# Pacing of the bias-row loads before the sparse-attention mixer, and reordering of the scalar and vector streams in the feed-forward stages

A Trainium2 kernel in raw Bass, reviewed for correctness before it was run.

## The reference

~~~python
import math
import jax, jax.numpy as jnp
from jax import lax
import numpy as np
D_MODEL = 1024
BATCH = 1
SEQ = 512
DEPTH = 2
EPS = 1e-6
D_FF = 2816
GLA_HEADS = 4
GLA_DK = 128
GLA_DV = 256
GLA_GATE_RANK = 16
GLA_GATE_TAU = 16.0
GLA_CHUNK = 64
GLA_QK = GLA_HEADS * GLA_DK
GLA_V = GLA_HEADS * GLA_DV
SSD_HEADS = 16
SSD_HEADDIM = 64
SSD_STATE = 128
SSD_GROUPS = 2
SSD_CONV = 4
SSD_CHUNK = 128
SSD_INNER = SSD_HEADS * SSD_HEADDIM
SSD_BC = SSD_GROUPS * SSD_STATE
SSD_CONV_CH = SSD_INNER + 2 * SSD_BC
HY_IN_SIZES = (GLA_QK, GLA_QK, GLA_V, GLA_V, GLA_GATE_RANK, SSD_INNER, SSD_CONV_CH, SSD_HEADS)
HY_IN_WIDTH = 2 * GLA_QK + 2 * GLA_V + GLA_GATE_RANK + SSD_INNER + SSD_CONV_CH + SSD_HEADS
MIX_WIDTH = GLA_V + SSD_INNER
DSA_HEADS = 16
DSA_Q_RANK = 256
DSA_LATENT = 128
DSA_VDIM = 64
IDX_HEADS = 16
IDX_DIM = 64
TOPK_MAX = 256
Q_BLOCK = 128
REL_BUCKETS = 32
REL_MAX_DIST = 128
kernel_name = 'hybrid_gla_ssd_dsa_macaron'
def rmsnorm(x, g):
    xf = x.astype(jnp.float32)
    y = xf * lax.rsqrt(jnp.mean(xf * xf, axis=-1, keepdims=True) + EPS)
    return (y * g.astype(jnp.float32)).astype(x.dtype)
def layernorm(x, g, b):
    xf = x.astype(jnp.float32)
    mu = jnp.mean(xf, axis=-1, keepdims=True)
    var = jnp.mean(jnp.square(xf - mu), axis=-1, keepdims=True)
    y = (xf - mu) * lax.rsqrt(var + EPS)
    return (y * g.astype(jnp.float32) + b.astype(jnp.float32)).astype(x.dtype)
def swiglu(h, wg, wu, wd):
    return (jax.nn.silu(h @ wg) * (h @ wu)) @ wd
def split_cols(t, sizes):
    idx = np.cumsum(np.array(sizes))[:-1].tolist()
    return jnp.split(t, idx, axis=-1)
def to_chunks(t, c):
    b, s = t.shape[0], t.shape[1]
    return jnp.moveaxis(t.reshape(b, s // c, c, *t.shape[2:]), 1, 0)
def from_chunks(t):
    t = jnp.moveaxis(t, 0, 1)
    return t.reshape(t.shape[0], t.shape[1] * t.shape[2], *t.shape[3:])
def causal_depthwise_conv(x, w, b):
    k, ch = w.shape
    y = lax.conv_general_dilated(x, w.reshape(k, 1, ch).astype(x.dtype), window_strides=(1,),
                                 padding=[(k - 1, 0)], dimension_numbers=('NWC', 'WIO', 'NWC'),
                                 feature_group_count=ch)
    return y + b.astype(x.dtype)
def gla_chunked(q, k, v, log_a):
    bsz, _, h, dk = q.shape
    dv = v.shape[-1]
    c = GLA_CHUNK
    mask = jnp.tril(jnp.ones((c, c), dtype=bool))[None, :, :, None, None]
    def step(state, inp):
        qc, kc, vc, gc = [t.astype(jnp.float32) for t in inp]
        b = jnp.cumsum(gc, axis=1)
        o_inter = jnp.einsum('bihk,bhkv->bihv', qc * jnp.exp(b), state)
        diff = b[:, :, None] - b[:, None]
        decay = jnp.exp(jnp.where(mask, diff, -jnp.inf))
        attn = jnp.einsum('bijhk,bjhk->bijh', qc[:, :, None] * decay, kc)
        o_intra = jnp.einsum('bijh,bjhv->bihv', attn, vc)
        b_last = b[:, -1]
        k_dec = kc * jnp.exp(b_last[:, None] - b)
        state = state * jnp.exp(b_last)[..., None] + jnp.einsum('bjhk,bjhv->bhkv', k_dec, vc)
        return state, o_inter + o_intra
    state0 = jnp.zeros((bsz, h, dk, dv), jnp.float32)
    _, o = lax.scan(step, state0, (to_chunks(q, c), to_chunks(k, c), to_chunks(v, c), to_chunks(log_a, c)))
    return from_chunks(o).astype(v.dtype)
def ssd_chunked(x, dt, a, bm, cm):
    bsz, _, h, p = x.shape
    n = bm.shape[-1]
    rep = h // bm.shape[2]
    c = SSD_CHUNK
    mask = jnp.tril(jnp.ones((c, c), dtype=bool))[None, :, :, None]
    def step(state, inp):
        xc, dtc, bc, cc = [t.astype(jnp.float32) for t in inp]
        bc = jnp.repeat(bc, rep, axis=2)
        cc = jnp.repeat(cc, rep, axis=2)
        acum = jnp.cumsum(dtc * a.astype(jnp.float32), axis=1)
        diff = acum[:, :, None] - acum[:, None]
        seg = jnp.exp(jnp.where(mask, diff, -jnp.inf))
        xdt = xc * dtc[..., None]
        scores = jnp.einsum('bihn,bjhn->bijh', cc, bc) * seg
        y_intra = jnp.einsum('bijh,bjhp->bihp', scores, xdt)
        y_inter = jnp.einsum('bihn,bhpn->bihp', cc * jnp.exp(acum)[..., None], state)
        a_last = acum[:, -1]
        w = jnp.exp(a_last[:, None] - acum)[..., None]
        state = state * jnp.exp(a_last)[..., None, None] + jnp.einsum('bjhn,bjhp->bhpn', bc * w, xdt)
        return state, y_intra + y_inter
    state0 = jnp.zeros((bsz, h, p, n), jnp.float32)
    _, y = lax.scan(step, state0, (to_chunks(x, c), to_chunks(dt, c), to_chunks(bm, c), to_chunks(cm, c)))
    return from_chunks(y).astype(x.dtype)
def gla_ssd_mixer(h, w_in, gla_w_gate2, gla_b_gate, gla_norm_g, ssd_conv_w, ssd_conv_b,
                  ssd_dt_bias, ssd_a_log, ssd_d, ssd_norm_g, w_out):
    bsz, s, _ = h.shape
    q, k, v, r, g_lr, z, xbc, dt = split_cols(h @ w_in, HY_IN_SIZES)
    q = q.reshape(bsz, s, GLA_HEADS, GLA_DK) * (GLA_DK ** -0.5)
    k = k.reshape(bsz, s, GLA_HEADS, GLA_DK)
    v = v.reshape(bsz, s, GLA_HEADS, GLA_DV)
    log_a = jax.nn.log_sigmoid((g_lr @ gla_w_gate2 + gla_b_gate).astype(jnp.float32)) / GLA_GATE_TAU
    o_gla = gla_chunked(q, k, v, log_a.reshape(bsz, s, GLA_HEADS, GLA_DK))
    o_gla = rmsnorm(o_gla, gla_norm_g.reshape(GLA_HEADS, GLA_DV)).reshape(bsz, s, GLA_V)
    o_gla = o_gla * jax.nn.silu(r)
    xbc = jax.nn.silu(causal_depthwise_conv(xbc, ssd_conv_w, ssd_conv_b))
    xs, bm, cm = split_cols(xbc, (SSD_INNER, SSD_BC, SSD_BC))
    xs = xs.reshape(bsz, s, SSD_HEADS, SSD_HEADDIM)
    dt = jax.nn.softplus((dt + ssd_dt_bias).astype(jnp.float32))
    a = -jnp.exp(ssd_a_log.astype(jnp.float32))
    y = ssd_chunked(xs, dt, a, bm.reshape(bsz, s, SSD_GROUPS, SSD_STATE), cm.reshape(bsz, s, SSD_GROUPS, SSD_STATE))
    y = (y + ssd_d[:, None].astype(y.dtype) * xs).reshape(bsz, s, SSD_INNER) * jax.nn.silu(z)
    y = rmsnorm(y.reshape(bsz, s, SSD_GROUPS, SSD_INNER // SSD_GROUPS),
                ssd_norm_g.reshape(SSD_GROUPS, SSD_INNER // SSD_GROUPS)).reshape(bsz, s, SSD_INNER)
    return jnp.concatenate([o_gla, y], axis=-1) @ w_out
def t5_bucket(rel):
    max_exact = REL_BUCKETS // 2
    relf = jnp.maximum(rel, 1).astype(jnp.float32)
    large = max_exact + (jnp.log(relf / max_exact) / math.log(REL_MAX_DIST / max_exact)
                         * (REL_BUCKETS - max_exact)).astype(jnp.int32)
    large = jnp.minimum(large, REL_BUCKETS - 1)
    return jnp.where(rel < max_exact, rel, large)
def dsa_mixer(h, w_dq, q_norm_g, w_uq, w_dkv, kv_norm_g, w_uv, w_o,
              idx_w_q, idx_w_k, idx_ln_g, idx_ln_b, idx_w_w, rel_bias):
    bsz, s, _ = h.shape
    q_lat = rmsnorm(h @ w_dq, q_norm_g)
    q = (q_lat @ w_uq).reshape(bsz, s, DSA_HEADS, DSA_LATENT)
    kv = rmsnorm(h @ w_dkv, kv_norm_g)
    q_idx = (q_lat @ idx_w_q).reshape(bsz, s, IDX_HEADS, IDX_DIM)
    k_idx = layernorm(h @ idx_w_k, idx_ln_g, idx_ln_b)
    w_idx = (h @ idx_w_w) * (IDX_HEADS ** -0.5 * IDX_DIM ** -0.5)
    topk = min(TOPK_MAX, s // 4)
    nb = s // Q_BLOCK
    key_pos = jnp.arange(s)
    def one_block(inp):
        qb, qib, wb, start = inp
        qpos = start + jnp.arange(Q_BLOCK)
        idx_logits = jnp.einsum('bqhd,bsd->bqhs', qib, k_idx).astype(jnp.float32)
        score = jnp.einsum('bqhs,bqh->bqs', jax.nn.relu(idx_logits), wb.astype(jnp.float32))
        score = jnp.where((key_pos[None, :] <= qpos[:, None])[None], score, -jnp.inf)
        _, sel = lax.top_k(score, topk)
        valid = sel <= qpos[None, :, None]
        kv_sel = jax.vmap(lambda kvb, ib: kvb[ib])(kv, sel)
        logits = jnp.einsum('bqhc,bqkc->bqhk', qb, kv_sel).astype(jnp.float32) * (DSA_LATENT ** -0.5)
        bias = rel_bias[t5_bucket(jnp.maximum(qpos[None, :, None] - sel, 0))]
        logits = logits + jnp.moveaxis(bias, 3, 2).astype(jnp.float32)
        logits = jnp.where(valid[:, :, None, :], logits, -jnp.inf)
        p = jax.nn.softmax(logits, axis=-1).astype(kv.dtype)
        return jnp.einsum('bqhk,bqkc->bqhc', p, kv_sel)
    o_lat = lax.map(one_block, (to_chunks(q, Q_BLOCK), to_chunks(q_idx, Q_BLOCK),
                                to_chunks(w_idx, Q_BLOCK), jnp.arange(nb) * Q_BLOCK))
    o_lat = from_chunks(o_lat)
    o = jnp.einsum('bshc,hcd->bshd', o_lat, w_uv).reshape(bsz, s, DSA_HEADS * DSA_VDIM)
    return o @ w_o
def setup_inputs(seed: int = 0) -> dict:
    key = jax.random.key(seed)
    keys = jax.random.split(key, 64)
    counter = [0]
    def nk():
        counter[0] += 1
        return keys[counter[0] - 1]
    def w(shape, fan_in):
        return jax.random.normal(nk(), shape, jnp.float32) * (fan_in ** -0.5)
    def gain(shape):
        return 1.0 + 0.02 * jax.random.normal(nk(), shape, jnp.float32)
    def small(shape, scale=0.02):
        return scale * jax.random.normal(nk(), shape, jnp.float32)
    ne, no = (DEPTH + 1) // 2, DEPTH // 2
    x = jax.random.normal(nk(), (BATCH, SEQ, D_MODEL), jnp.float32)
    dt0 = jnp.exp(jax.random.uniform(nk(), (ne, SSD_HEADS), jnp.float32, math.log(1e-3), math.log(1e-1)))
    ssd_dt_bias = dt0 + jnp.log(-jnp.expm1(-dt0))
    ssd_a_log = jnp.log(jax.random.uniform(nk(), (ne, SSD_HEADS), jnp.float32, 1.0, 16.0))
    return {
        'x': x,
        'ffn_norm_g': gain((DEPTH, 2, D_MODEL)),
        'ffn_w_gate': w((DEPTH, 2, D_MODEL, D_FF), D_MODEL),
        'ffn_w_up': w((DEPTH, 2, D_MODEL, D_FF), D_MODEL),
        'ffn_w_down': w((DEPTH, 2, D_FF, D_MODEL), D_FF),
        'mix_norm_g': gain((DEPTH, D_MODEL)),
        'hy_w_in': w((ne, D_MODEL, HY_IN_WIDTH), D_MODEL),
        'gla_w_gate2': w((ne, GLA_GATE_RANK, GLA_QK), GLA_GATE_RANK),
        'gla_b_gate': small((ne, GLA_QK), 0.1),
        'gla_norm_g': gain((ne, GLA_V)),
        'ssd_conv_w': w((ne, SSD_CONV, SSD_CONV_CH), SSD_CONV),
        'ssd_conv_b': small((ne, SSD_CONV_CH)),
        'ssd_dt_bias': ssd_dt_bias,
        'ssd_a_log': ssd_a_log,
        'ssd_d': gain((ne, SSD_HEADS)),
        'ssd_norm_g': gain((ne, SSD_INNER)),
        'hy_w_out': w((ne, MIX_WIDTH, D_MODEL), MIX_WIDTH),
        'dsa_w_dq': w((no, D_MODEL, DSA_Q_RANK), D_MODEL),
        'dsa_q_norm_g': gain((no, DSA_Q_RANK)),
        'dsa_w_uq': w((no, DSA_Q_RANK, DSA_HEADS * DSA_LATENT), DSA_Q_RANK),
        'dsa_w_dkv': w((no, D_MODEL, DSA_LATENT), D_MODEL),
        'dsa_kv_norm_g': gain((no, DSA_LATENT)),
        'dsa_w_uv': w((no, DSA_HEADS, DSA_LATENT, DSA_VDIM), DSA_LATENT),
        'dsa_w_o': w((no, DSA_HEADS * DSA_VDIM, D_MODEL), DSA_HEADS * DSA_VDIM),
        'idx_w_q': w((no, DSA_Q_RANK, IDX_HEADS * IDX_DIM), DSA_Q_RANK),
        'idx_w_k': w((no, D_MODEL, IDX_DIM), D_MODEL),
        'idx_ln_g': gain((no, IDX_DIM)),
        'idx_ln_b': small((no, IDX_DIM)),
        'idx_w_w': w((no, D_MODEL, IDX_HEADS), D_MODEL),
        'rel_bias': small((REL_BUCKETS, DSA_HEADS), 0.5),
        'final_norm_g': gain((D_MODEL,)),
    }
def reference(x, ffn_norm_g, ffn_w_gate, ffn_w_up, ffn_w_down, mix_norm_g,
              hy_w_in, gla_w_gate2, gla_b_gate, gla_norm_g, ssd_conv_w, ssd_conv_b,
              ssd_dt_bias, ssd_a_log, ssd_d, ssd_norm_g, hy_w_out,
              dsa_w_dq, dsa_q_norm_g, dsa_w_uq, dsa_w_dkv, dsa_kv_norm_g, dsa_w_uv, dsa_w_o,
              idx_w_q, idx_w_k, idx_ln_g, idx_ln_b, idx_w_w, rel_bias, final_norm_g):
    for layer in range(DEPTH):
        h = rmsnorm(x, ffn_norm_g[layer, 0])
        x = x + 0.5 * swiglu(h, ffn_w_gate[layer, 0], ffn_w_up[layer, 0], ffn_w_down[layer, 0])
        h = rmsnorm(x, mix_norm_g[layer])
        i = layer // 2
        if layer % 2 == 0:
            x = x + gla_ssd_mixer(h, hy_w_in[i], gla_w_gate2[i], gla_b_gate[i], gla_norm_g[i],
                                  ssd_conv_w[i], ssd_conv_b[i], ssd_dt_bias[i], ssd_a_log[i],
                                  ssd_d[i], ssd_norm_g[i], hy_w_out[i])
        else:
            x = x + dsa_mixer(h, dsa_w_dq[i], dsa_q_norm_g[i], dsa_w_uq[i], dsa_w_dkv[i],
                              dsa_kv_norm_g[i], dsa_w_uv[i], dsa_w_o[i], idx_w_q[i], idx_w_k[i],
                              idx_ln_g[i], idx_ln_b[i], idx_w_w[i], rel_bias)
        h = rmsnorm(x, ffn_norm_g[layer, 1])
        x = x + 0.5 * swiglu(h, ffn_w_gate[layer, 1], ffn_w_up[layer, 1], ffn_w_down[layer, 1])
    return rmsnorm(x, final_norm_g)
_drawn_inputs = setup_inputs
def setup_inputs(seed=0):
    import zlib
    import numpy as np
    out = dict(_drawn_inputs(seed))
    spreads = {}
    factors = {'ffn_norm_g': 2.902,
     'gla_b_gate': 2.834,
     'gla_norm_g': 5.303,
     'ssd_conv_b': 2.781,
     'ssd_d': 3.588,
     'ssd_norm_g': 3.74,
     'dsa_q_norm_g': 5.105,
     'dsa_kv_norm_g': 8.0,
     'idx_ln_g': 5.681,
     'idx_ln_b': 6.356,
     'final_norm_g': 2.773}
    for name, (base, spread) in spreads.items():
        noise = np.random.default_rng([zlib.crc32(name.encode()), seed]).standard_normal(out[name].shape)
        drawn = base * np.exp(spread * noise) if base else spread * noise
        out[name] = __import__('jax').numpy.asarray(drawn.astype(out[name].dtype))
    for name, factor in factors.items():
        out[name] = (out[name] * factor).astype(out[name].dtype)
    return out
~~~

## The kernel before

This version passed the check below.

Parts that the change does not touch are left out, as marked.

~~~python
from contextlib import ExitStack
import concourse.bass as bass
from concourse import mybir
F32 = mybir.dt.float32
F32R = mybir.dt.float32r
I32 = mybir.dt.int32
I8 = mybir.dt.int8
ALU = mybir.AluOpType
ACT = mybir.ActivationFunctionType
KB = 1024
P = 128
TOK = 512
D = 1024
KT = D // P
TT = TOK // P
HALF = [slice(0, TOK // 2), slice(TOK // 2, TOK)]
D_FF = 2816
FT = D_FF // P
EPS = 1e-6
GH, GDK, GDV, GRANK, GTAU = 4, 128, 256, 16, 16.0
GVT = GH * GDV // P
SH, SHD, SN, SG, TAPS = 16, 64, 128, 2, 4
SI = SH * SHD
XT = (SI + 2 * SG * SN) // P
HY_Q, HY_K, HY_V = 0, GH * GDK, 2 * GH * GDK
HY_R = HY_V + GH * GDV
HY_G = HY_R + GH * GDV
HY_Z = HY_G + GRANK
HY_XBC = HY_Z + SI
HY_DT = HY_XBC + XT * P
DT0 = 64
LEVELS, FAR, NEAR = 7, 2, 32
AH, AL, AV, AQR = 16, 128, 64, 256
IH, IDIM, TOPK = 16, 64, min(256, TOK // 4)
REL_BUCKETS, REL_MAX_DIST = 32, 128
LINE = TOK + P
LAG, RING = 4, 8
SKEW = 16
EARLY = TT * AH - 8
MASKED, TAKEN = -1e30, -3e38
SLOTS = 4
UC = KT * P
HC = UC // 2
PHASES = ((0, 4), (4, 4), (8, 4), (12, 4), (16, 6))
PLAIN = 4
BB, BA, BC = 0, 2, 6
STAGES = ["ffn0", "mix0", "ffn1", "ffn2", "mix1", "ffn3"]
def build_program(nc, a, out):
    ctx = ExitStack()
    with ctx:
        def sb(name, shape, dt=F32):
            return ctx.enter_context(nc.sbuf_tensor(name, shape, dt))
        def sem(name):
            return ctx.enter_context(nc.semaphore(name))
# ... lines 55 to 68 left out
        ps = ctx.enter_context(nc.psum_tensor("ps", [P, 8, 512], F32))
        ARENA = 99 * KB + 768
# ... lines 71 to 107 left out
        NEAR_BANK = {FAR: 0, FAR + 1: 1, FAR + 2: 2, FAR + 3: 3, FAR + 4: 0, LEVELS: 0}
# ... lines 109 to 128 left out
        acum_dram = nc.dram_tensor("acum_scratch", (SH, TOK), F32).ap()
# ... lines 130 to 158 left out
        line_dram = nc.dram_tensor("line_scratch", (AH, SKEW, LINE), F32).ap()
        NU = {"ffn": 2 * FT + (len(PHASES) - 1) * KT // 2 + KT, "mix0": 1 + 8 + 2 * GVT + KT + SI // P + XT + KT, "mix1": 18}
        NX = {"ffn": len(PHASES) * KT, "mix0": 2 * KT, "mix1": KT}
        UB, XB, un, xn = {}, {}, 0, KT
        for st in STAGES:
            UB[st], XB[st] = un, xn
            un += NU.get(st, NU["ffn"])
            xn += NX.get(st, NX["ffn"])
        NUNITS = un
        OPS, NORMS, XNORM = {}, {}, {}
        for st in STAGES:
            OPS[st] = 8 * len(OPS)
            NORMS[st] = len(NORMS)
            if st == "mix0":
                for e in ("gla", "ssd"):
                    OPS[e] = 8 * len(OPS)
                    NORMS[e] = len(NORMS)
            if st == "mix1":
                OPS["dsa"] = 8 * len(OPS)
            XNORM[st] = len(XNORM)
        NORMS["final"], XNORM["final"] = len(NORMS), len(XNORM)
        FFNS = [st for st in STAGES if st.startswith("ffn")]
        LAST, LAST_N = PHASES[-1]
        NDOWN = (len(PHASES) - 1) * KT
        def gate_unit(st, f):
            return UB[st] + 2 * f + max(0, min(f, LAST + 4) - 4)
        def pack_unit(st, f):
            return gate_unit(st, f) + 2
# ... lines 187 to 196 left out
        GATED = {"gla": 0, "ssd": KT}
# ... lines 198 to 201 left out
        GROUP_BANKS = (2, 6, 4)
        Z_BANKS = (1, 6, 7)
        def SPREAD_BANK(st):
            return 7 if st.startswith("ffn") else 3
        GAIN = {st: KT * int(st[3]) if st.startswith("ffn") else 32 + KT * int(st[3]) for st in STAGES}
        parts = [1] * NUNITS
        if "mix0" in UB:
            parts[UB["mix0"]] = 4
        if "mix1" in UB:
            parts[UB["mix1"]] = 3
        LAND, acc = [], [0] * SLOTS
        for n in range(NUNITS):
# ... lines 214 to 219 left out
        LINE_OUT, GATE_IN, SUMS_OUT = 16, 48, 64
        BIAS_IN = SUMS_OUT + 16 * (P // SKEW + 1)
# ... lines 222 to 240 left out
        X_WHOLE = xn - 2
# ... lines 242 to 267 left out
        IN_BIAS = [r for r in range(3 * AH, TT * AH) if r % 2 == 0 or r > EARLY]
        k_top, k_mask, k_causal = sem("k_top"), sem("k_mask"), sem("k_causal")
        R0, X0, V_ORDER = 9, 17, (1, 2, 3, 0)
        CONV = (8, 9, 10, 11) + tuple(range(8))
        T1 = X0 if "mix0" in STAGES else 0
        SCORE_BANKS = (0, 3, 2, 4 + (T1 + 2) % 4, 4 + (T1 + 3) % 4)
        TURN_BANKS = [2 + r % 2 for r in range(TT * AH - 2)] + [0, 1]
        NS, NA = (TT - 1) * IH, (TT - 2) * IH
        wg, wu, wd = a["ffn_w_gate"], a["ffn_w_up"], a["ffn_w_down"]
        w_in, w_out = a["hy_w_in"][0], a["hy_w_out"][0]
        GB_B, GB_N, GB_CB, GB_SN, GB_Q, GB_KV, GB_F, GB_CW = 48, 52, 60, 72, 80, 82, 83, 128
        block = ctx.enter_context(nc.Block())
        @block.sync
        def _(sp):
# ... lines 282 to 318 left out
            def column_params():
# ... lines 320 to 328 left out
                sp.dma_start(bucket_sb[:, :], a["bucket_onehot"]).then_inc(params_landed, 16)
            for st in STAGES:
                n = UB[st]
                if st.startswith("ffn"):
                    q = int(st[3])
                    g_src, u_src, d_src = (kp(w[q // 2, q % 2]) for w in (wg, wu, wd))
                    for f in range(FT):
                        for j in range(2):
                            if n + 2 * f + j > 1:
                                load(gate_unit(st, f) + j, 0, [(slot(gate_unit(st, f) + j), (g_src, u_src)[j][:, :, f * P:(f + 1) * P])])
                        if n == 0 and f == 1:
                            with nc.allow_non_contiguous_dma(reason="a few parameters, one number each"):
                                row_params()
                                column_params()
                        if 4 <= f < LAST + 4:
                            f0, c0 = f // 4 * 4 - 4, 2 * (f % 4) * P
                            load(pack_unit(st, f), 0, [(slot(pack_unit(st, f), 4, 2 * P), d_src[:, f0:f0 + 4, c0:c0 + 2 * P])])
                    n = columns(gate_unit(st, FT - 1) + 2, d_src[:, LAST:FT, :], 0, KT, LAST_N)
                elif st == "mix0":
                    w = kp(w_in)
                    s0 = slot(n)
# ... lines 350 to 376 left out
            for t in range(TT):
                for c in range(2):
                    if t < 2:
                        sp.wait_ge(low_half_out, 2 * t + c + 1)
                    elif c == 0:
                        sp.wait_ge(low_half_out, t + 3)
                    else:
# ... lines 384 to 387 left out
        def _(pool):
# ... lines 389 to 409 left out
                pool.wait_ge(gate_scaled, PLAIN * FFNS.index(st) + 2)
                for f in range(PLAIN, FT):
                    weight_sums(st, f)
            ffn("ffn0")
            pool.wait_ge(l_ev, 2)
            pool.dma_start(line_dram, line[:, :].rearrange("h (o c) -> h o c", o=1).to_broadcast([AH, SKEW, LINE])).then_inc(pool_landed, 16)
            if "mix0" in STAGES:
                pool.wait_ge(x_upd, XB["mix0"])
                pool.wait_ge(pool_landed, LINE_OUT)
                for r0 in (0, 32):
                    pool.dma_start(small[r0:r0 + GRANK, :], a["gla_w_gate2"][0]).then_inc(pool_landed, 16)
                pool.memset(gla_attn[:, :, :, :], 0.0).then_inc(g_zero, 1)
                pool.memset(gla_diag[:, :, :, :], 0.0).then_inc(g_zero, 1)
                pool.wait_ge(g_zero, 2)
                pool.wait_ge(g_mask, LEVELS - FAR + 1)
                for b in range(P // NEAR):
                    r = slice(b * NEAR, (b + 1) * NEAR)
                    pool.tensor_copy(gla_attn[r, :, :, r], gla_diag[r, :, :, :]).then_inc(pool_made, 1)
                pool.wait_ge(s_acum, TT)
                pool.dma_start(acum_dram, dt_tmp[DT0:DT0 + SH, 2, :]).then_inc(pool_landed, 16)
                pool.wait_ge(pool_landed, SUMS_OUT)
                pool.wait_ge(x_upd, XB["mix0"] + KT)
                for c in range(TT):
                    if c >= 2:
                        pool.wait_ge(s_y, SG * (c - 1))
                    pool.dma_start(acum_rows[:, c % 2, :, :],
                                   acum_dram[:, c * P:(c + 1) * P].rearrange("(o h) t -> o h t", o=1).to_broadcast([P, SH, P])
                                   ).then_inc(s_acb[c % 2], 16)
            ffn("ffn1")
            ffn("ffn2")
            if "mix1" in STAGES:
                pool.wait_ge(prod_done, 5 * (FFNS.index("ffn2") + 1) * (FT - PLAIN))
                for j, p0 in enumerate(range(0, P, SKEW)):
                    lines = bass.AP(tensor=line_dram.tensor, offset=P - 1 - p0, ap=[[LINE - 1, SKEW], [SKEW * LINE, AH], [1, TOK]])
                    pool.dma_start(bias_rows[p0:p0 + SKEW, :, :], lines).then_inc(pool_landed, 16)
                pool.dma_start(w_uv_sb[:, :, :], a["dsa_w_uv"][0].rearrange("h c d -> c h d")).then_inc(pool_landed, 16)
                pool.memset(causal_neg[:, :], 0.0).then_inc(a_cneg, 1)
                pool.wait_ge(a_cneg, 1)
                pool.affine_select(out=causal_neg[:, :], in_=causal_neg[:, :], compare_op=ALU.is_ge, fill=MASKED,
                                   base=0, pattern=[[-1, P]], channel_multiplier=1).then_inc(a_cneg, 1)
                pool.wait_ge(a_cneg, 2)
                pool.wait_ge(pool_landed, BIAS_IN)
                for h in range(AH):
                    pool.tensor_tensor(bias_rows[:, h, TOK - P:TOK], bias_rows[:, h, TOK - P:TOK], causal_neg[:, :], ALU.add).then_inc(pool_made, 1)
                pool.wait_ge(d_trev, 1)
                for h in range(IH):
                    g = NA + h
                    pool.wait_ge(d_relu, g + 1)
                    wcol = index_w_tok[:, TT - 1, h:h + 1]
                    if h == 0:
                        pool.tensor_scalar(index_scores[:, TT - 2, :], sq[:, g % 3, :], wcol, 1.0, ALU.mult, ALU.mult).then_inc(d_last, 1)
                    else:
                        pool.tensor_scalar(sq[:, g % 3, :], sq[:, g % 3, :], wcol, 1.0, ALU.mult, ALU.mult).then_inc(d_wtd, 1)
                        pool.wait_ge(d_wtd, h)
                        pool.wait_ge(d_last, h)
                        pool.tensor_tensor(index_scores[:, TT - 2, :], index_scores[:, TT - 2, :], sq[:, g % 3, :], ALU.add).then_inc(d_last, 1)
                for r in range(TT * AH - 2):
                    w = P * (r // AH + 1)
                    pool.wait_ge(a_rec, r + 1)
                    q = r % RING
                    pool.tensor_scalar(probs[:, q, 0:w], probs[:, q, 0:w], stat[:, 2, q:q + 1], 1.0,
                                       ALU.mult, ALU.mult).then_inc(a_nrm, 1)
            ffn("ffn3")
        @block.scalar
        def _(act):
            def produce_hi(n, i=0):
                if n >= NUNITS:
# ... lines 477 to 498 left out
            def line_out():
# ... lines 500 to 504 left out
                act.activation(gains[:, GB_CW:GB_CW + 48], ps[:, 7, 2 * P:2 * P + 48], ACT.Copy).then_inc(gains_ready, 1)
            def rms_out(st):
                act.wait_ge(bc_done, NORMS[st] + 1)
                act.activation(rms_rows[:, :], ps[:, SPREAD_BANK(st), :], ACT.Copy).then_inc(rb_ready, 1)
# ... lines 509 to 513 left out
            def ffn(st, nxt):
                n, q = UB[st], FFNS.index(st)
                fb, gb, kb = FT * q, PLAIN * q, (FT - PLAIN) * q
                def silu(f):
                    act.wait_ge(gate_scaled, gb + f + 2)
                    act.activation(silu_gate[:, f % 2, :], silu_gate[:, f % 2, :], ACT.Silu).then_inc(silu_done, 1)
                def silu_half(f, half):
                    k, dst = kb + f - PLAIN, silu_gate[:, f % 2, HALF[half]]
                    if half == 0:
                        act.wait_ge(gate_low_steps, 2 * k + 2)
                    else:
                        act.wait_ge(gate_high_steps, 2 * k + 1)
                    act.activation(dst, dst, ACT.Silu).then_inc(silu_half_done, 1)
                def keep(f, i):
                    k, j = kb + f - PLAIN, f % 2
                    act.wait_ge(prod_done, 5 * k + i + 1)
                    dst, bank, half = ((silu_gate, BB, 0), (prod, BB, 0), (silu_gate, BC, 1), (prod, BB, 1))[i]
                    if i == 0:
                        act.wait_ge(mul_done, fb + f)
                    if i == 1:
                        act.wait_ge(alo_done, fb + f)
                    act.activation(dst[:, j, HALF[half]], ps[:, bank + j, HALF[0]], ACT.Copy).then_inc(kept, 1)
                def act_high(f):
                    act.wait_ge(mul_done, fb + f + 2)
                    act.activation(act_hi[:, f % 8, :], prod[:, f % 2, :], ACT.Copy).then_inc(ahi_done, 1)
                def s_high(i):
                    k0, half = ((0, 0), (4, 1), (0, 1), (4, 0))[i]
                    dst = s_hi[:, i, :, :] if i < 3 else h_hi[:, 0:4, HALF[1]]
                    act.wait_ge(s_made, 4 * (q + 1))
                    if i == 3:
                        act.wait_ge(unit_used, n + 2 * PLAIN)
                    act.activation(dst, s_raw[:, k0:k0 + 4, HALF[half]], ACT.Copy).then_inc(s_hi_ready, 1)
                def t_high(f):
                    k = kb + f - PLAIN
                    act.wait_ge(t_made, 4 * (k + 1))
                    if k >= 2:
                        act.wait_ge(prod_done, 5 * (k - 1))
                    act.activation(mix_hi[:, f % 2, :], mix_raw, ACT.Copy).then_inc(t_hi_ready, 1)
                act.wait_ge(x_upd, XB[st])
                for k in range(KT):
                    act.activation(s_raw[:, k, :], x[:, k, :], ACT.Copy, scale=gains[:, GAIN[st] + k:GAIN[st] + k + 1]).then_inc(s_hi_ready, 1)
                produce_hi(n + 4)
                rms_out(st)
                s_high(0)
                s_high(1)
                silu(0)
                produce_hi(n + 5)
                s_high(2)
                act_high(0)
                produce_hi(n + 6)
                silu(1)
                produce_hi(n + 7)
                act_high(1)
                t_high(PLAIN)
                produce_hi(n + 8)
                silu(2)
                produce_hi(n + 9)
                act_high(2)
                if st == STAGES[0]:
                    line_out()
                for f in range(PLAIN, FT):
                    nxt_unit = gate_unit(st, f) + 2
                    if f == PLAIN:
                        silu(f - 1)
                    else:
                        silu_half(f - 1, 1)
                    if f == PLAIN:
                        s_high(3)
                    produce_hi(nxt_unit)
                    act_high(f - 1)
                    if f < FT - 1:
                        t_high(f + 1)
                    keep(f, 0)
                    produce_hi(nxt_unit + 1)
                    if f >= LAST + 4:
                        keep(f, 1)
                        silu_half(f, 0)
                    else:
                        produce_hi(nxt_unit + 2)
                        keep(f, 1)
                        silu_half(f, 0)
                    keep(f, 2)
                    keep(f, 3)
                n = gate_unit(st, FT - 1) + 2
                produce_hi(n + 2)
                silu_half(FT - 1, 1)
                produce_hi(n + 3)
                act_high(FT - 1)
                for m in range(KT if nxt != "final" else KT - 2):
                    produce_hi(n + m + SLOTS)
                    next_x(nxt, XB[st] + NDOWN, m)
            def mix0(nxt):
                n = UB["mix0"]
                act.wait_ge(params_landed, 16 * 19)
                produce_hi(n + SLOTS)
                rms_out("mix0")
                for t in range(1, 4):
                    produce_hi(n + t + SLOTS)
                R = slice(DT0, DT0 + SH)
                act.wait_ge(s_dta, 1)
                act.activation(dt_tmp[R, 0, :], small[R, :], ACT.Abs).then_inc(s_dt, 1)
                act.wait_ge(s_dt, 1)
                act.activation(dt_tmp[R, 0, :], dt_tmp[R, 0, :], ACT.Exp, scale=-1.0).then_inc(s_dt, 1)
                act.wait_ge(g_gate_b, GH + 1)
                g0, g1 = gla_level[:, 0, :, :], gla_level[:, 1, :, :]
                act.activation(g0, g1, ACT.Abs).then_inc(g_abs, 1)
# ... lines 620 to 646 left out
                for s in range(8):
# ... lines 648 to 658 left out
                    if 0 < s <= FAR:
                        blocks_out(s - 1)
                    if s + 2 < LEVELS and s != 2:
                        level_exp(s + 2)
                    if s == LEVELS - 1:
# ... lines 664 to 683 left out
                operand_hi("gla", o_hi, lambda d: r_gate(7) if d == 3 else None)
                n0 = UB["mix0"] + 25
                for m in range(KT):
                    act.wait_ge(h_normed, m + 1)
# ... lines 688 to 735 left out
                for m in range(KT):
                    act.wait_ge(s_gate, m + 1)
                    act.activation(y_hi[:, m, :], xbc[:, m, :], ACT.Copy, scale=gains[:, GB_SN + m:GB_SN + m + 1]).then_inc(ohi_done, 1)
                    act.activation(ysq[:, m, :], xbc[:, m, :], ACT.Square).then_inc(sq_ready, 1)
                n0 = UB["mix0"] + NU["mix0"] - KT
                for m in range(KT):
                    produce_hi(n0 + m + SLOTS)
# ... lines 743 to 749 left out
            def mix1(nxt):
                n = UB["mix1"]
                produce_hi(n + SLOTS)
                rms_out("mix1")
                produce_hi(n + 1 + SLOTS)
                act.wait_ge(tile_out, T1 + 4 + 2)
# ... lines 756 to 780 left out
                def score_out(q):
                    w = P * (q % 4 // 2 + 2) if q < NA else TOK
                    act.wait_ge(d_ix, q + 1)
                    if q >= NA + 3:
                        act.wait_ge(d_last, q - NA - 2)
                    elif q >= 3:
                        act.wait_ge(d_acc, q - 2)
                    act.activation(sq[:, q % 3, 0:w], ps[:, SCORE_BANKS[q % 5], 0:w], ACT.Relu).then_inc(d_relu, 1)
# ... lines 789 to 798 left out
                NR = TT * AH
# ... lines 800 to 823 left out
                for r0 in range(0, NR + LAG + 4, 2):
# ... lines 825 to 830 left out
                    if LAG <= r0 < NR + LAG:
                        for r in pair:
                            p_out(r - LAG)
                    if r0 >= LAG + 2 and (r0 - LAG - 2) % 8 == 6:
                        values_out((r0 - LAG - 2) // 8)
                    if EARLY <= r0 < EARLY + KT:
# ... lines 837 to 840 left out
                    if r0 in (NR - 2, NR + LAG + 2):
                        half = r0 // NR
                        act.wait_ge(a_o, 2 * TT - 1 + half)
                        for d in range(4 * half, 4 * half + 4):
                            act.activation(o_hi[:, d, TOK - P:TOK], att_out[:, d, TOK - P:TOK], ACT.Copy).then_inc(ohi_done, 1)
                n0 = n + NU["mix1"] - KT
                for m in range(KT):
                    produce_hi(n0 + m + SLOTS)
                    next_x(nxt, XB["mix1"], m)
            act.wait_ge(consts_ready, 1)
            act.activation(rs[:, 3, 8:9], ones[:, 0:1], ACT.Copy)
# ... lines 852 to 864 left out
            produce_hi(3)
            for k, st in enumerate(STAGES):
                nxt = (STAGES + ["final"])[k + 1]
                if st.startswith("ffn"):
                    ffn(st, nxt)
                elif st == "mix0":
                    mix0(nxt)
                else:
                    mix1(nxt)
            def half_square(m, g):
                act.wait_ge(x_upd, X_WHOLE + 2 * g + m - KT + 3)
# ... lines 876 to 878 left out
            def half_gained(m, g):
                act.activation(x_gained[:, m, HALF[g]], x[:, m, HALF[g]], ACT.Copy, scale=gains[:, GB_F + m:GB_F + m + 1]).then_inc(x_gained_ready, 1)
            def scaled(t, c, turned, g):
                act.wait_ge(rstd_ready, NORMS["final"] + 1 + g)
                act.wait_ge(x_turned, KT + turned)
# ... lines 884 to 889 left out
            half_square(KT - 1, 1)
            scaled(0, 0, 1, 0)
            scaled(0, 1, 2, 0)
            half_gained(KT - 1, 1)
            scaled(1, 0, 3, 0)
            scaled(1, 1, 4, 0)
            scaled(2, 0, 5, 1)
            scaled(3, 0, 8, 1)
        @block.vector
        def _(dve):
# ... lines 900 to 911 left out
            def newton(val, y, t, amid=None):
                step(dve.tensor_scalar(t.bitcast(I32), val.bitcast(I32), 1, None, ALU.logical_shift_right))
                step(dve.tensor_scalar(y.bitcast(I32), t.bitcast(I32), -1.0, float(0x5f3759df), ALU.mult, ALU.add))
                for r in range(3):
# ... lines 916 to 918 left out
                    if r < 2:
                        step(last)
                    if r == 0 and amid:
                        amid()
                return last
# ... lines 924 to 954 left out
            def last_updates(xc, n, scale, nxt, groups=None):
                for m in range(KT if nxt != "final" else KT - 2):
# ... lines 957 to 960 left out
                    if m:
                        next_low(nxt, m - 1)
                        add_square(nxt, m - 1)
                    if m < KT - 1 and not (groups and m == KT - 2):
                        produce_lo(n + m + SLOTS)
                if nxt == "final":
# ... lines 967 to 999 left out
            def ffn(st, nxt):
                n, q = UB[st], FFNS.index(st)
                fb, gb, kb = FT * q, PLAIN * q, (FT - PLAIN) * q
                def h_sums():
# ... lines 1004 to 1017 left out
                def t_low(f):
                    dve.wait_ge(t_hi_ready, kb + f - PLAIN + 1)
                    dve.tensor_tensor(mix_lo[:, f % 2, :], mix_raw, mix_hi[:, f % 2, :].bitcast(F32), ALU.subtract).then_inc(t_lo_ready, 1)
                def scaled(f):
                    j, F = f % 2, fb + f
                    if f == 0:
# ... lines 1024 to 1039 left out
                    dve.tensor_tensor(prod[:, f % 2, :], gate, prod[:, f % 2, :], ALU.mult).then_inc(mul_done, 1)
                def act_low(f):
                    dve.wait_ge(ahi_done, fb + f + 1)
                    dve.tensor_tensor(act_lo[:, f % 8, :], prod[:, f % 2, :], act_hi[:, f % 8, :].bitcast(F32), ALU.subtract).then_inc(alo_done, 1)
                def gate_low(f):
                    k, j = kb + f - PLAIN, f % 2
                    dst = silu_gate[:, j, HALF[0]]
                    dve.wait_ge(unit_used, gate_unit(st, f) + 1)
                    dve.wait_ge(kept, 4 * k + 1)
                    dve.tensor_tensor(dst, ps[:, BA + j, HALF[0]], dst, ALU.add).then_inc(gate_low_steps, 1)
                    dve.wait_ge(gate_low_steps, 2 * k + 1)
                    dve.tensor_tensor(dst, dst, rms_rows[:, HALF[0]], ALU.mult).then_inc(gate_low_steps, 1)
                def up_sums(f):
                    k, j = kb + f - PLAIN, f % 2
                    dve.wait_ge(kept, 4 * k + 4)
                    dve.tensor_tensor(prod[:, j, HALF[1]], prod[:, j, HALF[1]], silu_gate[:, j, HALF[1]], ALU.add).then_inc(up_high_summed, 1)
                    dve.wait_ge(unit_used, gate_unit(st, f) + 2)
                    dve.tensor_tensor(prod[:, j, HALF[0]], ps[:, BC + j, HALF[0]], prod[:, j, HALF[0]], ALU.add).then_inc(up_scaled, 1)
                def gate_high(f):
                    k, j = kb + f - PLAIN, f % 2
                    dve.wait_ge(prod_done, 5 * (k + 1))
                    dve.wait_ge(up_high_summed, k + 1)
                    dve.tensor_tensor(silu_gate[:, j, HALF[1]], ps[:, BB + j, HALF[0]], rms_rows[:, HALF[1]], ALU.mult).then_inc(gate_high_steps, 1)
                def add_down(f, j):
                    d = 2 * (f - 4) + j
                    if j == 0:
                        dve.wait_ge(down_done, NDOWN // 2 * q + d // 2 + 1)
                    else:
                        dve.wait_ge(unit_used, pack_unit(st, f) + 1)
                    dve.wait_ge(x_upd, XB[st] + d)
                    xt = x[:, d % KT:d % KT + 1, :]
                    dve.scalar_tensor_tensor(out=xt, in0=ps[:, 4 + j:5 + j, :], scalar=0.5, in1=xt,
                                             op0=ALU.mult, op1=ALU.add).then_inc(x_upd, 1)
                h_sums()
                produce_lo(n + 4)
                s_low(0)
                scaled(0)
                s_low(1)
                product(0)
                produce_lo(n + 5)
                s_low(2)
                act_low(0)
                produce_lo(n + 6)
                scaled(1)
                product(1)
                produce_lo(n + 7)
                act_low(1)
                t_low(PLAIN)
                produce_lo(n + 8)
                scaled(2)
                product(2)
                produce_lo(n + 9)
                act_low(2)
                for f in range(PLAIN, FT):
                    nxt_unit = gate_unit(st, f) + 2
                    added = 4 <= f - 1 < LAST + 4
                    if f == PLAIN:
                        scaled(f - 1)
                    else:
                        gate_high(f - 1)
                    product(f - 1)
                    if f == PLAIN:
                        s_low(3)
                    act_low(f - 1)
                    if added:
                        add_down(f - 1, 0)
                    produce_lo(nxt_unit)
                    if added:
                        add_down(f - 1, 1)
                    gate_low(f)
                    produce_lo(nxt_unit + 1)
                    if f < FT - 1:
                        t_low(f + 1)
                    if f < LAST + 4:
                        produce_lo(nxt_unit + 2)
                    up_sums(f)
                n = gate_unit(st, FT - 1) + 2
# ... lines 1117 to 1122 left out
            def mix0(nxt):
                n = UB["mix0"]
                dve.wait_ge(params_landed, 16 * 19)
                dve.wait_ge(gains_ready, 3)
# ... lines 1127 to 1135 left out
                R = slice(DT0, DT0 + SH)
# ... lines 1137 to 1420 left out
            def mix1(nxt):
                n = UB["mix1"]
                dve.wait_ge(a_cneg, 2)
                dve.tensor_copy(identr[:, :], ident[:, :]).then_inc(a_const, 1)
# ... lines 1425 to 1427 left out
                def latent_rms(i, bank, cols):
# ... lines 1429 to 1432 left out
                    newton(rs[:, 0, lo:hi], rs[:, 1, lo:hi], rs[:, 2, lo:hi]).then_inc(d_rs, 1)
                def scaled(t, dst):
                    dve.wait_ge(unit_used, n + t + 1)
                    return dve.tensor_tensor(dst, ps[0:dst.shape[0], 4 + (T1 + t) % 4, :], rms_rows[0:dst.shape[0], :], ALU.mult)
                produce_lo(n + SLOTS)
                dve.wait_ge(rb_ready, XNORM["mix1"] + 1)
                scaled(0, index_k_raw[0:IDIM, :]).then_inc(d_kx, 1)
                W = slice(IDIM, IDIM + IH)
                dve.scalar_tensor_tensor(out=index_k_raw[W, :], in0=ps[W, 4 + T1 % 4, :], scalar=float(IH) ** -0.5 * float(IDIM) ** -0.5,
                                         in1=rms_rows[W, :], op0=ALU.mult, op1=ALU.mult).then_inc(tile_out, 1)
                scaled(1, q_latent_raw[:, 0, :]).then_inc(tile_out, 1)
                produce_lo(n + 1 + SLOTS)
                scaled(2, q_latent_raw[:, 1, :]).then_inc(tile_out, 1)
                latent_rms(1, 2, ((0, IDIM), (4, AQR)))
                produce_lo(n + 2 + SLOTS)
# ... lines 1448 to 1451 left out
                for d in range(2):
                    dve.wait_ge(d_hi, d + 1)
                    dve.tensor_tensor(q_latent_lo[:, d, :], sq[:, d, :], q_latent_hi[:, d, :].bitcast(F32), ALU.subtract).then_inc(d_ql, 1)
                scaled(3, kv_raw[:, :]).then_inc(d_kvr, 1)
                dve.wait_ge(d_bc, 2)
                dve.wait_ge(d_kc, 1)
# ... lines 1458 to 1465 left out
                ROUNDS, FIRST_ROUNDS = TOPK // 8, 24
# ... lines 1467 to 1514 left out
                NR = TT * AH
# ... lines 1516 to 1573 left out
                for d in range(KT):
# ... lines 1575 to 1577 left out
                    dve.tensor_tensor(o_lo[:, d, c], att_out[:, d, c], o_hi[:, d, c].bitcast(F32), ALU.subtract).then_inc(opnd_ready, 1)
                last_updates(XB["mix1"], n + NU["mix1"] - KT, 1.0, nxt)
            dve.sem_inc(sq_ready, KT)
            dve.sem_inc(sq_added, KT - 1)
# ... lines 1582 to 1621 left out
            produce_lo(3)
            for k, st in enumerate(STAGES):
                nxt = (STAGES + ["final"])[k + 1]
                if st.startswith("ffn"):
                    ffn(st, nxt)
                elif st == "mix0":
                    mix0(nxt)
                else:
                    mix1(nxt)
            def half_add(m, g):
                dve.wait_ge(unit_used, NUNITS - KT + 2 * g + m + 1)
# ... lines 1633 to 1652 left out
        def _(pe):
# ... lines 1654 to 1686 left out
            def very_first_units():
# ... lines 1688 to 1721 left out
                pe.wait_ge(x_upd, 3)
                spread(NORMS[STAGES[0]], [SPREAD_BANK(STAGES[0])])
                pe.wait_ge(x_upd, 5)
            def bias_line_and_params():
# ... lines 1726 to 1757 left out
            def ffn(st, nxt):
                n, q = UB[st], FFNS.index(st)
                fb, gb, kb = FT * q, PLAIN * q, (FT - PLAIN) * q
                xc = XB[st] + NDOWN
                def product(dst, w_at, c0, rh, rl, start):
                    for k in range(4):
                        wh, wl = (w[:, c0 + k * P:c0 + (k + 1) * P] for w in w_at)
                        pe.matmul(dst, wh, rh[:, k, :], start=start and k == 0, stop=False, skip_group_check=True)
                        pe.matmul(dst, wh, rl[:, k, :], start=False, stop=False, skip_group_check=True)
                        mm = pe.matmul(dst, wl, rh[:, k, :], start=False, stop=k == 3, skip_group_check=True)
# ... lines 1768 to 1771 left out
                def seven(f):
# ... lines 1773 to 1778 left out
                    if first:
                        pe.wait_ge(gate_scaled, gb + PLAIN)
                    elif second:
                        pe.wait_ge(up_scaled, fb + PLAIN - 1)
                    else:
                        pe.wait_ge(gate_high_steps, 2 * (k - 2) + 1)
                    product(b, gate, 0, *a11, True).then_inc(prod_done, 1)
                    if first:
                        pe.wait_ge(gate_scaled, gb + PLAIN + 1)
                    elif second:
                        pe.wait_ge(up_scaled, fb + PLAIN)
                    else:
# ... lines 1791 to 1797 left out
                    if not (first or second):
                        pe.wait_ge(up_scaled, F - 1)
                    elif st == STAGES[0]:
                        pe.wait_ge(l_ev, 2)
                        pe.wait_ge(gains_ready, 3)
# ... lines 1803 to 1828 left out
                def down(m, ks):
# ... lines 1830 to 1838 left out
                    for k in ks:
                        if m == 0:
                            pe.wait_ge(alo_done, fb + LAST + k + 2)
                        r = (LAST + k) % 8
                        wh, wl = w_hi[:, s, k * P:(k + 1) * P], w_lo[:, s, k * P:(k + 1) * P]
# ... lines 1844 to 1910 left out
            def mix0(nxt):
                n = UB["mix0"]
                first_units(n, (4, 5), "mix0")
                for t in (2, 3):
# ... lines 1915 to 1917 left out
                    for h in (2 * t - 4, 2 * t - 3):
                        R = slice(32 * (h % 2), 32 * (h % 2) + GRANK)
# ... lines 1920 to 2015 left out
                R = slice(DT0, DT0 + SH)
# ... lines 2017 to 2152 left out
            def mix1(nxt):
# ... lines 2154 to 2164 left out
                def blocks(t, ks):
                    u = n + t
                    if ks[0] == 0:
                        pe.wait_ge(x_upd, XB["mix1"] - 3 + (T1 + t) % 4)
                        pe.wait_ge(tile_out, T1 + t + 1)
                        pe.wait_ge(lo_ready, u + 1)
# ... lines 2171 to 2178 left out
                for t in range(2):
                    pe.wait_ge(x_upd, XB["mix1"] - 3 + (T1 + t) % 4)
                    pe.wait_ge(tile_out, T1 + t + 1)
                first_units(n, [4 + (T1 + u) % 4 for u in range(2)], "mix1")
# ... lines 2183 to 2189 left out
                R = slice(IDIM, IDIM + IH)
# ... lines 2191 to 2200 left out
                latent_spread(0, 4).then_inc(d_bc, 1)
                pe.wait_ge(rb_ready, XNORM["mix1"] + 1)
                latent_spread(3, 0).then_inc(d_bc, 1)
                blocks(3, range(5, KT))
# ... lines 2205 to 2218 left out
                def score(q):
                    t, b = (q // 4, q % 4 // 2 + 1) if q < NA else ((q - NA) // 2, TT - 1)
                    w = P * (b + 1)
                    R = slice((q % 2) * IDIM, (q % 2 + 1) * IDIM)
# ... lines 2223 to 2250 left out
                NR = TT * AH
# ... lines 2252 to 2333 left out
                for m in range(2, KT):
                    if m >= 4:
                        pe.wait_ge(x_upd, XB["mix1"] + m - 3)
                    unit(n0 + m, 4 + m % 4, o_hi, o_lo, KT, 0)
            pe.wait_ge(consts_ready, 5)
# ... lines 2339 to 2352 left out
            LOW, HIGH = range(4), range(4, KT)
# ... lines 2354 to 2368 left out
_INS = ["x", "ffn_norm_g", "ffn_w_gate", "ffn_w_up", "ffn_w_down", "mix_norm_g", "final_norm_g",
# ... lines 2370 to 2382 left out
def kernel(**inputs):
# ... lines 2384 to 2388 left out
    for name in _INS:
        arrays[f"in_{name}"] = np.ascontiguousarray(inputs[name])
        aps[name] = nc.dram_tensor(f"in_{name}", arrays[f"in_{name}"].shape, F32, kind="ExternalInput").ap()
    for name, value in _CONSTS().items():
        arrays[f"in_{name}"] = value
        aps[name] = nc.dram_tensor(f"in_{name}", value.shape, F32, kind="ExternalInput").ap()
    out = nc.dram_tensor("out", (1, TOK, D), F32, kind="ExternalOutput").ap()
# ... lines 2396 to 2399 left out
~~~

## The change

The eight loads that fill `bias_rows` are spread over the end of `ffn2` and the start of `mix1`, each released by one more consumed weight unit, so they do not compete with weight loads in one burst. In the first feed-forward stage the RMS rows are evacuated before the `s_raw` copies, and the first gate tile is scaled and activated before the operand sums. In every feed-forward stage the first Strassen evacuation, `keep(f, 0)`, moves earlier at two trips so that TensorE gets its bank back sooner.

~~~diff
--- before.py
+++ after.py
@@ -439,8 +439,9 @@
             ffn("ffn2")
             if "mix1" in STAGES:
                 pool.wait_ge(prod_done, 5 * (FFNS.index("ffn2") + 1) * (FT - PLAIN))
                 for j, p0 in enumerate(range(0, P, SKEW)):
+                    pool.wait_ge(unit_used, UB["mix1"] - 2 + j)
                     lines = bass.AP(tensor=line_dram.tensor, offset=P - 1 - p0, ap=[[LINE - 1, SKEW], [SKEW * LINE, AH], [1, TOK]])
                     pool.dma_start(bias_rows[p0:p0 + SKEW, :, :], lines).then_inc(pool_landed, 16)
                 pool.dma_start(w_uv_sb[:, :, :], a["dsa_w_uv"][0].rearrange("h c d -> c h d")).then_inc(pool_landed, 16)
                 pool.memset(causal_neg[:, :], 0.0).then_inc(a_cneg, 1)
@@ -549,15 +550,21 @@
                     if k >= 2:
                         act.wait_ge(prod_done, 5 * (k - 1))
                     act.activation(mix_hi[:, f % 2, :], mix_raw, ACT.Copy).then_inc(t_hi_ready, 1)
                 act.wait_ge(x_upd, XB[st])
+                if st == STAGES[0]:
+                    rms_out(st)
                 for k in range(KT):
                     act.activation(s_raw[:, k, :], x[:, k, :], ACT.Copy, scale=gains[:, GAIN[st] + k:GAIN[st] + k + 1]).then_inc(s_hi_ready, 1)
                 produce_hi(n + 4)
-                rms_out(st)
+                if st == STAGES[0]:
+                    silu(0)
+                else:
+                    rms_out(st)
                 s_high(0)
                 s_high(1)
-                silu(0)
+                if st != STAGES[0]:
+                    silu(0)
                 produce_hi(n + 5)
                 s_high(2)
                 act_high(0)
                 produce_hi(n + 6)
@@ -576,15 +583,19 @@
                     if f == PLAIN:
                         silu(f - 1)
                     else:
                         silu_half(f - 1, 1)
+                    produce_hi(nxt_unit)
                     if f == PLAIN:
+                        keep(f, 0)
                         s_high(3)
-                    produce_hi(nxt_unit)
+                    elif f - 1 == LAST + 4:
+                        keep(f, 0)
                     act_high(f - 1)
                     if f < FT - 1:
                         t_high(f + 1)
-                    keep(f, 0)
+                    if f != PLAIN and f - 1 != LAST + 4:
+                        keep(f, 0)
                     produce_hi(nxt_unit + 1)
                     if f >= LAST + 4:
                         keep(f, 1)
                         silu_half(f, 0)
@@ -1069,12 +1080,15 @@
                     dve.wait_ge(x_upd, XB[st] + d)
                     xt = x[:, d % KT:d % KT + 1, :]
                     dve.scalar_tensor_tensor(out=xt, in0=ps[:, 4 + j:5 + j, :], scalar=0.5, in1=xt,
                                              op0=ALU.mult, op1=ALU.add).then_inc(x_upd, 1)
+                if st == STAGES[0]:
+                    scaled(0)
                 h_sums()
                 produce_lo(n + 4)
                 s_low(0)
-                scaled(0)
+                if st != STAGES[0]:
+                    scaled(0)
                 s_low(1)
                 product(0)
                 produce_lo(n + 5)
                 s_low(2)
~~~

## The check

The check is the build for the chip, then a run in the instruction-level simulator with its race detector on. The run must end, and the outputs must be finite and agree with the reference within bounds. The ways it can end:

A. it passes
B. a data race: two accesses to the same memory (SBUF, PSUM or DRAM) that nothing orders, a PSUM bank conflict among them
C. a semaphore race: a wait that different increments can meet, or an increment or clear that is not ordered with a wait and can change what the wait sees
D. deadlock or hang: instructions wait on each other for ever, whether the build finds the cycle, the simulator stops, or the run times out
E. NaN or inf turns up in an output or on the way
F. wrong values: finite, but they differ from the reference by more than the check allows
G. a read of memory that was never written or still holds another tile's data, or an access out of bounds
H. the build refuses the kernel: no space, an operand or instruction that the hardware rules do not allow, or a check of the builder such as low-precision accumulation
I. the chip stops the program with an error

## The review, before the run

**Pool waits before `mix1` (highest risk).** The loop `for j, p0 in enumerate(range(0, P, SKEW))` has P = 128 and SKEW = 16, so j runs 0 to 7. The new `pool.wait_ge(unit_used, UB["mix1"] - 2 + j)` therefore asks for UB-2 up to UB+5.

In numbers, a feed-forward stage has 44 + 16 + 8 = 68 units and `mix0` has 61. UB["mix1"] is 68 + 61 + 68 + 68 = 265, and the waits run from 263 to 270.

`unit_used` counts consumed units. `dve.wait_ge(unit_used, n + t + 1)` in the `mix1` `scaled` reads unit n+t's result, so a count of 270 means that unit 269, the fifth of `mix1`, has been used.

Unit 269 needs its low part. `ffn2` ends with 8 down units from n = 257. Producing `n + m + SLOTS` reaches at most 257 + 7 + 4 = 268 there. Unit 269 is `produce_lo(n + SLOTS)` inside the VectorE `mix1`.

The first four `mix1` units project h. By size, the next six are the query and index-query projections of `q_latent`. VectorE makes that operand in `scaled(1, q_latent_raw[:, 0, :])` and its successors.

VectorE's `mix1` opens with `dve.wait_ge(a_cneg, 2)`. The two increments of `a_cneg` are Pool's `memset` of `causal_neg` and its `affine_select`, both after the DMA loop in Pool's program order.

The ring is as follows:
- Pool waits for unit 269 to be used.
- TensorE waits for VectorE's low part and latent.
- VectorE waits for `a_cneg` 2.
- Pool reaches `a_cneg` only after the loop.

ScalarE cannot break the ring, because it waits on `tile_out, T1 + 4 + 2`, which VectorE increments in `mix1`. The stop may come a trip earlier: TensorE finishes `blocks(3, range(5, KT))` only after `latent_spread`, which depends on VectorE's statistics. That would hold j = 6 at count 269.

Before the change, Pool waited only for `prod_done` of `ffn2`, so `a_cneg` always arrived. The Trainium skill's page on debugging hangs names an unsatisfiable set of semaphore waits as a cause of kernel-level hangs.

**Reuse of `bias_rows` memory.** The `prod_done` wait still precedes the loop and the new waits only delay the writes. Safe.

**`ffn0` ordering.** ScalarE now runs `rms_out`, the `s_raw` copies, `produce_hi(n + 4)`, then `silu(0)`. VectorE runs `scaled(0)`, then `h_sums`. `silu(0)` needs `gate_scaled` 2, which comes from `scaled(0)`, now ahead of anything that waits on `s_high`. `scaled(0)` needs `rb_ready`, which `rms_out` gives first. `h_sums` then finds the `s_raw` copies issued. No cycle.

**Pool start in `ffn0`.** `gate_scaled` 2 now arrives before `h_sums`, so Pool passes its wait ahead of `weight_sums` earlier. `mix_raw` and `s_raw` already coexist, since `t_high(PLAIN)` precedes `s_high(3)`, so no overlap is apparent. The left-out Pool lines are a small residual doubt.

**`keep(f, 0)` moved.** Its own waits, `prod_done` 5k+1 and `mul_done`, travel with it.
- At f = 4 it now precedes `s_high(3)` and `act_high(3)`. It needs only the first product, which uses `a11` and waits on `gate_scaled`.
- At f - 1 = 20, so f = 21, `act_high(20)` feeds `act_low(20)` and the last down phase (16, 6), which runs after all products, and the first product of f = 21 waits for neither.
- Each trip still performs exactly one `keep(f, 0)`, so the `kept` counts (4 per trip) hold.

**Shapes, dtypes, numerics.** No operand, index or arithmetic changes.

The place deserving least trust is the upper end of the `unit_used` waits against `dve.wait_ge(a_cneg, 2)`.

A 5%, B 6%, C 2%, D 83%, E 1%, F 1%, G 1%, H 1%, I 0%

Forecast: D.

## The result

The version deadlocked.

~~~text
DeadlockException: Deadlock detected!
simulate(): machine quiescent with 12 timeline(s) still parked — deadlock:
  core 0 I-1563: parked on SemWait { wait: SyncWait { sync_type: semaphore, id: 106, ant_name: Some("unit_used"), wait_mode: sem_ge_imm, wait_value: Some(268), wait_reg: None }, receive_overhead_ns: 8 }
  core 0 I-21008: parked on SemWait { wait: SyncWait { sync_type: semaphore, id: 217, ant_name: Some("a_const"), wait_mode: sem_ge_imm, wait_value: Some(2), wait_reg: None }, receive_overhead_ns: 12 }
  core 0 I-4370: parked on SemWait { wait: SyncWait { sync_type: semaphore, id: 159, ant_name: Some("tile_out"), wait_mode: sem_ge_imm, wait_value: Some(23), wait_reg: None }, receive_overhead_ns: 8 }
  core 0 I-4372: parked on DeviceAcquire { device: Engine { engine: Activation, component: WAIT_STAGE }, role: OTHER, parts: DeviceParts { mask: 65535, mode: 0 } }
  core 0 I-4373: parked on DeviceAcquire { device: Engine { engine: Activation, component: WAIT_STAGE }, role: OTHER, parts: DeviceParts { mask: 65535, mode: 0 } }
  core 0 I-4375: parked on DeviceAcquire { device: Engine { engine: Activation, component: WAIT_STAGE }, role: OTHER, parts: DeviceParts { mask: 65535, mode: 0 } }
  core 0 I-4377: parked on DeviceAcquire { device: Engine { engine: Activation, component: WAIT_STAGE }, role: OTHER, parts: DeviceParts { mask: 65535, mode: 0 } }
  core 0 I-819: parked on SemWait { wait: SyncWait { sync_type: semaphore, id: 105, ant_name: Some("lo_ready"), wait_mode: sem_ge_imm, wait_value: Some(270), wait_reg: None }, receive_overhead_ns: 0 }
  core 0 I-9023: parked on SemWait { wait: SyncWait { sync_type: semaphore, id: 216, ant_name: Some("a_cneg"), wait_mode: sem_ge_imm, wait_value: Some(2), wait_reg: None }, receive_overhead_ns: 7 }
  core 0 I-9024: parked on DeviceAcquire { device: Engine { engine: DVE, component: WAIT_STAGE }, role: OTHER, parts: DeviceParts { mask: 65535, mode: 0 } }
  core 0 I-9026: parked on DeviceAcquire { device: Engine { engine: DVE, component: WAIT_STAGE }, role: OTHER, parts: DeviceParts { mask: 65535, mode: 0 } }
  core 0 I-9028: parked on DeviceAcquire { device: Engine { engine: DVE, component: WAIT_STAGE }, role: OTHER, parts: DeviceParts { mask: 65535, mode: 0 } }
  Core 0: DVE waits for PL, PL waits for PE, PE waits for DVE.
  Core 0: DVE is stuck at I-9023 (TensorCopy, kernel.py:1438): a_cneg (Sem216) is 0 and must be >= 2. PL I-1569 (Memset, kernel.py:447) would add 1, but comes 4 instructions after I-1563, where PL is stuck; 1 more instruction would add to it.
[cut]
~~~

## The repair

A later version passed the same check. Against the failing version:

~~~diff
--- before.py
+++ after.py
@@ -433,27 +433,27 @@
                     if c >= 2:
                         pool.wait_ge(s_y, SG * (c - 1))
                     pool.dma_start(acum_rows[:, c % 2, :, :],
                                    acum_dram[:, c * P:(c + 1) * P].rearrange("(o h) t -> o h t", o=1).to_broadcast([P, SH, P])
                                    ).then_inc(s_acb[c % 2], 16)
             ffn("ffn1")
             ffn("ffn2")
             if "mix1" in STAGES:
                 pool.wait_ge(prod_done, 5 * (FFNS.index("ffn2") + 1) * (FT - PLAIN))
+                pool.memset(causal_neg[:, :], 0.0).then_inc(a_cneg, 1)
+                pool.wait_ge(a_cneg, 1)
+                pool.affine_select(out=causal_neg[:, :], in_=causal_neg[:, :], compare_op=ALU.is_ge, fill=MASKED,
+                                   base=0, pattern=[[-1, P]], channel_multiplier=1).then_inc(a_cneg, 1)
                 for j, p0 in enumerate(range(0, P, SKEW)):
                     pool.wait_ge(unit_used, UB["mix1"] - 2 + j)
                     lines = bass.AP(tensor=line_dram.tensor, offset=P - 1 - p0, ap=[[LINE - 1, SKEW], [SKEW * LINE, AH], [1, TOK]])
                     pool.dma_start(bias_rows[p0:p0 + SKEW, :, :], lines).then_inc(pool_landed, 16)
                 pool.dma_start(w_uv_sb[:, :, :], a["dsa_w_uv"][0].rearrange("h c d -> c h d")).then_inc(pool_landed, 16)
-                pool.memset(causal_neg[:, :], 0.0).then_inc(a_cneg, 1)
-                pool.wait_ge(a_cneg, 1)
-                pool.affine_select(out=causal_neg[:, :], in_=causal_neg[:, :], compare_op=ALU.is_ge, fill=MASKED,
-                                   base=0, pattern=[[-1, P]], channel_multiplier=1).then_inc(a_cneg, 1)
                 pool.wait_ge(a_cneg, 2)
                 pool.wait_ge(pool_landed, BIAS_IN)
                 for h in range(AH):
                     pool.tensor_tensor(bias_rows[:, h, TOK - P:TOK], bias_rows[:, h, TOK - P:TOK], causal_neg[:, :], ALU.add).then_inc(pool_made, 1)
                 pool.wait_ge(d_trev, 1)
                 for h in range(IH):
                     g = NA + h
                     pool.wait_ge(d_relu, g + 1)
                     wcol = index_w_tok[:, TT - 1, h:h + 1]
~~~

## Which parts matter

Each of these was run through the same check:

- only the part of the repair at lines 442 to 442 (from `for j, p0 in enumerate(range(0, P, SKEW)):`) of the failing version: failed with a data race ("RaceCondition: Single-core race (core 0) / READ(causal_neg_116) without proper synchronization with prior op WRITE(causal_neg_116) which is Pool instruction #252, but this READ is only synchronized with Pool instructions through #242. / Prior Instruction I-1574 :  PL Memset out=[dt.float32@causal_neg_116_set:[[128, 128], [1, 128]]] mode=Const constant=0  update:S[a_cneg]++1")
- only the part of the repair at lines 447 to 450 (from `pool.memset(causal_neg[:, :], 0.0).then_inc(a_cneg, 1)`) of the failing version: deadlocked, as before

## Why

**Code order on each engine**

- **Pool.** First comes the wait for the products of `ffn2`, then the eight-trip loop with `pool.wait_ge(unit_used, UB["mix1"] - 2 + j)`, then the `w_uv_sb` load. Only after these come `pool.memset(causal_neg[:, :], 0.0).then_inc(a_cneg, 1)` and the `affine_select`, the two instructions the tool counts as adding to `a_cneg`.
- **VectorE.** Its `mix1` begins with `dve.wait_ge(a_cneg, 2)`. The copy behind that wait carries `.then_inc(a_const, 1)`. All of VectorE's `mix1` work follows.
- **TensorE.** It uses units in order. `first_units(n, ...)` covers the first two units of `mix1`, and later units follow.

**Arithmetic**

A feed-forward stage has 68 units and `mix0` has 61, so `UB["mix1"]` is 265. The loop waits for 263 up to 270. The tool shows a wait for 268, which is trip j = 5. Pool waits in order, so 267 had been reached, which means units 265 and 266 were used and unit 267 was not. This fits TensorE being past its first pair.

**The ring**

- VectorE is stuck at I-9023 with `a_cneg` at 0.
- Pool's memset "comes 4 instructions after I-1563". Counted out, these are the loads of j = 6 and j = 7, the `w_uv_sb` load and the memset.
- Pool waits for TensorE to use unit 267.
- The tool closes the ring with "PE waits for DVE". I-21008, parked on `a_const` 2, is probably TensorE's instruction. One increment of `a_const` sits on the very copy where VectorE is stuck.

ScalarE's `tile_out` 23 is `T1 + 4 + 2` = 17 + 6. VectorE raises `tile_out` later in `mix1`, so ScalarE is a victim of the ring. The `lo_ready` 270 wait is probably the load engine's and is also downstream of VectorE.

**The repair**

It moves the memset, its wait and the `affine_select` in front of the loop. They then stand behind the `prod_done` wait, which `ffn2` meets without `mix1`, and no longer behind the paced waits. `a_cneg` reaches 2, VectorE and TensorE proceed, and the paced waits are met. The waits keep their values, so this cures the ring and does not merely silence the check.

The runs of parts separate the two halves:

- **Early copy added, late copy kept.** The deadlock gives way to a race on `causal_neg`. The first copy has already raised `a_cneg` to 2, so the waits for 1 and 2 no longer order anything behind the second memset. Counting Pool's instructions fits the message. If #242 is the early `affine_select`, eight loads and the `w_uv_sb` load come next, and the late memset is #252.
- **Late copy removed, no early copy.** It deadlocks as before, since neither of those increments remains.

So the early copy breaks the ring, and removing the late one keeps the buffer from being written twice. Both are needed.

The reordered `rms_out`, `scaled(0)`, `silu(0)` and `keep(f, 0)` lines are untouched by the repair and pass with it, so they have no part in the fault.

**Not settled**

The line at which TensorE waits for `a_const` is not printed, nor is the other increment of `a_const`. The reader named in the race is not shown. Whether capping the paced waits at 267, with the mask left in place, would also pass is not run.

## On a chip

Yes, it would hang there too: the ring is made of plain semaphore waits in the kernel's own program, and no timing resolves it. The Trainium skill's page on debugging hangs lists an unsatisfiable set of semaphore waits among the causes of kernel hangs. No chip run is shown.

## The review in hindsight

The review was right. The deciding step was to place the two `a_cneg` increments behind the DMA loop in Pool's order and set them against `dve.wait_ge(a_cneg, 2)` at the head of VectorE's `mix1`, while the loop asked for units that belong to `mix1`.

The exact stopping point was off. The review expected the stop at 270, or "a trip earlier" at 269. Pool stopped at 268, on j = 5.

It built TensorE's dependence from the low part of unit 269 and the latent operand. The parked wait that is probably TensorE's was more direct: `a_const` 2. `dve.tensor_copy(identr[:, :], ident[:, :]).then_inc(a_const, 1)` stands right behind the `a_cneg` wait, so it was visible that `a_const` is held back by the same wait. TensorE's own wait for `a_const` is in lines left out, so the exact trip could not be read off.

The clearance of the `ffn` reorderings held. They remain in the version that passed.

## What to carry to other kernels

When a wait is added to an engine's stream, list every increment that comes later in that stream, and check whether the awaited progress needs any of them. A wait on a counter that runs past a stage boundary deserves particular care, because the new stage may open by waiting for this engine. When an initialisation is moved ahead, remove the old copy: a second write behind semaphore counts that are already met can be a data race with its readers, as the partial repair showed.
